# A change to a kernel

A Trainium2 kernel in raw Bass. Each change is traced through the code before it is run; then its result is given, and at the end why.

## The inputs

From the reference program:

~~~python
D_MODEL = 1024
BATCH = 1
SEQ = 256
DEPTH = 2
N_MIXERS = 3
GRID_W = 64
Q_BLOCK = 128
EPS = 1e-6
D_FF = 2816
FFN_RES = 0.5
DIFF_HEAD_DIM = 64
DIFF_HEADS = D_MODEL // (2 * DIFF_HEAD_DIM)
ROPE_THETA = 500000.0
ROPE_DIMS = DIFF_HEAD_DIM // 4
NA_HEAD_DIM = 64
NA_HEADS = D_MODEL // NA_HEAD_DIM
NA_WIN_H = 8
NA_WIN_W = 16
GQA_HEAD_DIM = 64
GQA_Q_HEADS = D_MODEL // GQA_HEAD_DIM
GQA_KV_HEADS = GQA_Q_HEADS // 4
AXIAL_THETA = 10000.0
N_A = len(range(0, DEPTH, N_MIXERS))
N_B = len(range(1, DEPTH, N_MIXERS))
N_C = len(range(2, DEPTH, N_MIXERS))
DEPTH_2 = 1
HEAD_DIM = 64
N_MOBA_HEADS = 8
N_FOX_HEADS = 8
MOBA_WIDTH = N_MOBA_HEADS * HEAD_DIM
FOX_WIDTH = N_FOX_HEADS * HEAD_DIM
MOBA_BLOCK = 256
MOBA_TOPK = 3
Q_CHUNK = 128
ROPE_DIM = HEAD_DIM // 4
D_FF_2 = 11 * D_MODEL // 4
CONV_WIDTH = 3
NORM_EPS = 1e-6
N_BRANCH = 2
NEG_INF = -1e30
IN_SPLITS = (MOBA_WIDTH, MOBA_WIDTH, MOBA_WIDTH, FOX_WIDTH, FOX_WIDTH, FOX_WIDTH, N_FOX_HEADS, N_BRANCH * D_MODEL)
def setup_inputs(seed=0):
    out = dict(first_inputs(seed))
    for name, value in second_inputs(seed + 1).items():
        if name != "x":
            out[name + "_2"] = value
    return out
def setup_inputs(seed=0):
    import zlib
    import numpy as np
    out = dict(_drawn_inputs(seed))
    spreads = {}
    factors = {'attn_norm_g_2': 8.0,
     'b_forget_2': 8.0,
     'b_gate_2': 5.538,
     'moba_q_norm_g_2': 8.0,
     'moba_k_norm_g_2': 8.0,
     'fox_q_norm_g_2': 8.0,
     'fox_k_norm_g_2': 8.0,
     'ffn_norm_g_2': 6.829,
     'ffn_conv_b_2': 8.0}
    for name, (base, spread) in spreads.items():
        noise = np.random.default_rng([zlib.crc32(name.encode()), seed]).standard_normal(out[name].shape)
        drawn = base * np.exp(spread * noise) if base else spread * noise
        out[name] = __import__('jax').numpy.asarray(drawn.astype(out[name].dtype))
    for name, factor in factors.items():
        out[name] = (out[name] * factor).astype(out[name].dtype)
    return out
~~~

## The kernel

This version passes the check below. Parts that the changes do not touch are left out, as marked.

~~~python
from contextlib import ExitStack
import concourse.bass as bass
from concourse import mybir
F32 = mybir.dt.float32
F32R = mybir.dt.float32r
ALU = mybir.AluOpType
ACT = mybir.ActivationFunctionType
AX_X = mybir.AxisListType.X
P = 128
S = 256
NT = S // P
D = 1024
KT = D // P
# ... lines 14 to 19 left out
UP = KT // 2
# ... lines 21 to 24 left out
GR = S // GW
NAH = 16
MASKED = -1e30
TAPS = 3
NAP = 16
SPLIT = (0, 1, 3, 4, 5, 7, 8, 11)
XB = [sum(8 if q in SPLIT else 4 for q in range(r)) for r in range(12)]
C_ID, C_ROPE, C_WIN, C_CAUS, C_TRI, C_FLIP, C_HEAD, C_END = 0, 128, 192, 256, 384, 896, 1024, 1032
B_ATTN, B_FFN, B_SUB, B_CONV, B_END = 0, 8, 16, 17, 17 + 4 * 22
def build(nc, x, norm_g, ffn1_wg, ffn1_wu, ffn1_wd, ffn2_wg, ffn2_wu, ffn2_wd, diff_w_in, diff_w_out,
# ... lines 35 to 37 left out
          ffn_conv_b_2, w_ffn_down_2, const_pack, out):
    ctx = ExitStack()
    with ctx:
        def sb(name, shape, dt=F32):
            return ctx.enter_context(nc.sbuf_tensor(name, shape, dt))
        def sem(name):
            return ctx.enter_context(nc.semaphore(name))
# ... lines 45 to 48 left out
        xhi = sb("xhi", [P, KT, S], F32R)
        xlo = sb("xlo", [P, KT, S], F32R)
        thi = sb("thi", [P, 2, S], F32R)
        tlo = sb("tlo", [P, 2, S], F32R)
        qkv = sb("qkv", [P, NT, 3 * D])
        qT = sb("qT", [P, KT, S])
        kT = sb("kT", [P, KT, S])
        osb = sb("osb", [P, NT, D])
        kT1 = osb[:].rearrange("p t (k s) -> p (t k) s", s=S)
        sqa = sb("sqa", [P, D])
        aux = sb("aux", [P, 8192])
        gpost = sb("gpost", [P, D])
        ex = sb("ex", [P, 3, 2, S])
        aT = sb("aT", [P, 2, 4, P])
        cst = sb("cst", [P, C_END])
        rowsA = sqa[0:96, 0:P]
        rowsB = sqa[0:B_END, P:2 * P]
        o_sb = qkv[:, :, 0:D]
        gA = sb("gA", [P, 96])
        gB = sb("gB", [P, B_END])
        qkg = sb("qkg", [P, 4, HD])
        lamv = sb("lamv", [P, 4, HD])
        lamp = sb("lamp", [P, 2, HD])
        lam = sb("lam", [P, 8])
        nh = sb("nh", [P, 32])
        ssx = sb("ssx", [P, NT])
        rx = sb("rx", [P, NT])
        ssy = sb("ssy", [P, NT, 2])
        ry = sb("ry", [P, NT])
        sso = sb("sso", [P, NT, 32])
        ro = sb("ro", [P, NT, 32])
        nmx = sb("nmx", [P, 2, 2])
        rs = sb("rs", [P, NT, 16])
        ri = sb("ri", [P, NT, 16])
        wf = sb("wf", [P, KT, 8])
        wfx = sb("wfx", [P, KT, 16], F32R)
        bfg = sb("bfg", [P, 8])
        lf = sb("lf", [P, 3, NT, 8])
        lf4 = aux[:, 6144:6144 + NT * P].rearrange("p (t c) -> p t c", t=NT)
        cB = aux[:, 6144 + S:6144 + 2 * S]
        cH = thi[:, 0]
        cL = thi[:, 1]
        cR = [(xhi, xlo)[hd // 4][:, UP + hd % 4] for hd in range(8)]
        wgt = sb("wgt", [P, 2])
        cw = sb("cw", [P, 4, 2])
        ident = cst[:, C_ID:C_ID + P]
        rope = cst[:, C_ROPE:C_ROPE + 64].rearrange("p (t c) -> p t c", t=NT)
        win = cst[:, C_WIN:C_WIN + GW]
        flip = cst[:, C_FLIP:C_FLIP + P]
        caus = cst[:, C_CAUS:C_CAUS + P]
        tri = cst[:, C_TRI:C_TRI + 2 * S].rearrange("p (t c) -> p t c", t=NT)
        silu = qkv[:, 0, 0:512].rearrange("p (t c) -> p t c", t=NT)
        hs = qkv[:, 0, 512:1024].rearrange("p (t c) -> p t c", t=NT)
        ug = qkv[:, 0, 1024:2048].rearrange("p (t c) -> p t c", t=NT)
        cv0 = qkv[:, 1, 0:512].rearrange("p (f c) -> p f c", f=2)
        cv1 = qkv[:, 1, 512:1024].rearrange("p (f c) -> p f c", f=2)
        cv2 = qkv[:, 1, 1024:1536].rearrange("p (f c) -> p f c", f=2)
        nab = aux[:, :].rearrange("p (t h c) -> p t h c", t=NT, h=NAH)
        gates = aux[:, 0:4096].rearrange("p (t c) -> p t c", t=NT)
        bgate = aux[:, 4096:6144]
        head_row = cst[:, C_HEAD:C_HEAD + 8]
        sq4 = [sqa[:]] + [qT[:, 4 * i:4 * i + 4, :].rearrange("p k c -> p (k c)") for i in range(2)] + [sqa[:]]
        thiB, tloB = xhi[:, KT - 2:KT], xlo[:, KT - 2:KT]
        junk = ex[:].rearrange("p a b c -> p (a b c)")[:, 0:D]
        pad = qT[0:120, :, :].rearrange("p k c -> p (k c)")[:, 0:254].rearrange("p (a c) -> p a c", a=2)
        ps = ctx.enter_context(nc.psum_tensor("ps", [P, 8, 512], F32))
        Y, Z = 0, 4
        scratch = nc.dram_tensor("rpb_scratch", (240, 127), F32, kind="Internal").ap()
        s_dma = [sem(f"unit_landed{i}") for i in range(RING)]
        s_hi = sem("hi_done")
        s_lo = sem("lo_done")
        s_used = sem("unit_used")
        s_cst = sem("ident_landed")
        s_cst2 = sem("consts_landed")
# ... lines 123 to 129 stand in the diff
        s_gp = sem("post_gain_landed")
        s_src = sem("xt_source_ready")
        s_tr = sem("xt_transposed")
        s_xh = sem("xt_hi")
        s_xl = sem("xt_lo")
        s_ssx = sem("pre_norm_sum")
        s_rx = sem("pre_norm_rstd")
        s_si = sem("silu_done")
        s_hc = sem("hidden_ready")
        s_ht = sem("hidden_transposed")
        s_hth = sem("hidden_hi")
        s_htl = sem("hidden_lo")
        s_ssy = sem("post_norm_sum")
        s_ry = sem("post_norm_rstd")
        s_qa = sem("chunk_evac_act")
        s_qv = sem("chunk_evac_dve")
        s_qr = sem("qkv_ready")
        s_qt = sem("qk_transposed")
        s_qta = sem("qT_ready")
        s_ktv = sem("kT_ready")
        s_kta = sem("kT1_ready")
        s_kz = sem("kT_rest_zero")
        s_sc = sem("scores_done")
        s_mx = sem("max_done")
        s_ex = sem("exp_done")
        s_a = sem("probs_ready")
        s_at = sem("probs_transposed")
        s_ate = sem("probsT_ready")
        s_pv = sem("pv_done")
        s_sq = sem("head_squares")
        s_ss = sem("head_sums")
        s_ro = sem("head_rstd")
        s_v = sem("dve_step")
        s_p = sem("pool_step")
        s_pad = sem("pad_set")
        s_rp = sem("rpb_landed")
        s_scr = sem("scratch_written")
        s_nab = sem("bias_landed")
        s_nar = sem("bias_ready")
        s_lam = sem("lambda_landed")
        s_lsum = sem("lambda_sums")
        s_lexp = sem("lambda_exp")
        s_b2 = sem("block2_small_landed")
        s_aux2 = sem("block2_aux_landed")
        s_wf = sem("forget_weights_landed")
        s_wfh = sem("forget_hi")
        s_wfl = sem("forget_lo")
        s_fz = sem("forget_logits")
        s_fe = sem("forget_act")
        s_fv = sem("forget_dve")
        s_fc = sem("forget_cumsum")
        s_fh = sem("forget_cumsum_hi")
        s_fr = sem("forget_terms_ready")
        s_one = sem("forget_ones_set")
        s_fcv = sem("forget_rows_ready")
        s_sub = sem("sublayer_gain_ready")
        s_g = sem("gate_logits")
        s_sg = sem("gates_ready")
        s_cw = sem("conv_taps")
        s_ug = sem("up_copied")
        s_ut = sem("up_transposed")
        s_c0 = sem("conv_tap2")
        s_c1 = sem("conv_tap1")
        s_cc = sem("conv_hidden")
        s_t1 = sem("conv_tap1_half")
        s_si2 = sem("conv_silu")
        s_out = sem("out_written")
        block = ctx.enter_context(nc.Block())
        def bank(b, t=0, w=2):
            return ps[:, b:b + w, :].rearrange("p b c -> p (b c)")
        def used(n0):
            return RING + n0 + 1
# ... lines 202 to 208 left out
        def hi(act, n0, it=0):
# ... lines 210 to 214 left out
            nc.scalar.copy(whi[:, s], raw[:, s]).then_inc(s_hi, 1)
        def lo(dve, n0, it=0):
# ... lines 217 to 258 left out
        def turn_half(pe, r, t, b):
# ... lines 260 to 265 left out
            for k in range(4):
                ins = nc.tensor.transpose(turned(t, 4 * b + k), h[:, t, (4 * b + k) * P:(4 * b + k + 1) * P], ident)
# ... lines 268 to 304 left out
        def col_unit(pe, n0, it, j, banks):
            s = slot(n0)
            pe.wait_ge(s_lo, RING + n0 + 1 + RING * it)
            for i in range(2):
                k = 2 * j + i
                last = mm3([ps[:, b] for b in banks], xhi[:, k], xlo[:, k], s, i, k == 0, k == KT - 1)
            last.then_inc(s_used, 1)
        def row_unit(pe, n0, it, ahi, alo, base, start, stop, between=None):
# ... lines 313 to 341 left out
        def keep_warm(pe, count, out_):
            for _ in range(count):
                nc.tensor.matmul(out_, ident, ident, start=True, stop=True)
        def turn_out(pe, r, src, half, base, step, reverse=False):
            for t in range(NT):
                pe.wait_ge(s_src, 4 * (r - 1) + 2 * half + t + 1)
                for k in range(UP):
                    o = ps[:, base + step * t, k * P:(k + 1) * P]
                    a = src[:, t, (UP * half + k) * P:(UP * half + k + 1) * P]
                    ins = nc.tensor.matmul(o, a, flip, start=True, stop=True) if reverse else nc.tensor.transpose(o, a, ident)
# ... lines 352 to 383 left out
        def gainA(layer, j):
            return lambda k: gA[:, (layer * 6 + j) * KT + k:(layer * 6 + j) * KT + k + 1]
# ... lines 386 to 486 left out
        def gate_up(pe, n0, it, units=range(UP)):
# ... lines 488 to 526 left out
        def ffn_pe(pe, f, n0, r, nr, mid=None):
            b = NCH * f
            def hidden_t(c):
                pe.wait_ge(s_hc, 2 * b + 2 * c + 2)
                for j in range(2):
                    for t in range(NT):
                        ins = nc.tensor.transpose(ps[:, Z + 2 + j, t * P:(t + 1) * P],
                                                  hs[:, t, j * P:(j + 1) * P], ident)
                ins.then_inc(s_ht, 1)
            ffn_pe_with(pe, f, n0, r, hidden_t, nr=nr, mid=mid)
        def ffn_act(act, f, n0, r):
# ... lines 538 to 543 left out
            def hidden(c, j):
                if j == 0:
                    act.wait_ge(s_ht, b + c + 1)
                if isinstance(c, int) and c == LAST:
                    nc.scalar.copy(thiB[:, j], ps[:, Z + 2 + j, 0:S]).then_inc(s_hth, 1)
                    return
                rows_used(act, n0, c, j)
                nc.scalar.copy(thi[:, j], ps[:, Z + 2 + j, 0:S]).then_inc(s_hth, 1)
# ... lines 552 to 609 left out
        def proj_sp(sp, n0, w, cols=(0, 1)):
            part_sp(sp, n0, w, cols)
            for j in range(UP, KT):
# ... lines 613 to 664 left out
        def qk_turn(pe, m, kind, which):
            for bk in range(4):
                if which == 1:
                    pe.wait_ge(s_qta, 4 * m + bk + 1)
                for p in (2 * bk, 2 * bk + 1):
                    c0 = qk_cols(kind, p)[which]
                    for t in range(NT):
# ... lines 672 to 675 left out
                        else:
                            ins = nc.tensor.transpose(o, a, ident)
# ... lines 678 to 683 left out
        def kT_act(act, m):
            for bk in range(4):
                act.wait_ge(s_qt, 8 * m + 4 + bk + 1)
                nc.scalar.copy(kT1[HD:P, 2 * bk:2 * bk + 2, :].rearrange("p k c -> p (k c)"),
# ... lines 688 to 695 left out
        def attn_pe(pe, m, kind, between):
# ... lines 697 to 721 left out
            def turn(i):
# ... lines 723 to 732 left out
                for c in range(1 if kind == "diff" else 2):
                    for st in range(keys(kind, t)):
                        ins = nc.tensor.transpose(ps[:, Y + 1 + 2 * (i % 2), (2 * c + st) * P:(2 * c + st + 1) * P],
                                                  ex[:, i % NEX, c, st * P:(st + 1) * P], ident)
# ... lines 737 to 761 left out
        def attn_act(act, m, kind, between):
# ... lines 763 to 773 left out
            for i in range(NTASK + 2):
                between(i)
                if i >= 2:
# ... lines 777 to 784 left out
                    nc.scalar.copy(dst[:, 0:n, 0:k], src[:, 0:n, 0:k]).then_inc(s_ate, 1)
# ... lines 786 to 800 left out
        def attn_dve(dve, steps, m, kind, between):
# ... lines 802 to 827 left out
            for i in range(NTASK + 1):
                between(i)
                if i in (6, 7) and kind == "b2":
# ... lines 831 to 833 left out
                    nc.vector.tensor_tensor((xhi, xlo)[i - 6][:, UP:KT], cB.unsqueeze(1).broadcast_to([P, 4, S]),
# ... lines 835 to 895 left out
        def conv_ffn_pe(pe):
            n0 = n["f4"]
            def turn(c):
                pe.wait_ge(s_ug, 2 * c + 2)
                for g in range(2):
                    for j in range(2):
                        for t in range(NT):
                            ins = nc.tensor.transpose(ps[:, Z + 2 + g, j * S + t * P:j * S + (t + 1) * P],
                                                      ug[:, t, g * FC + j * P:g * FC + (j + 1) * P], ident)
                ins.then_inc(s_ut, 1)
            ffn_pe_with(pe, 4, n0, 11, turn, early=True)
        def conv_ffn_act(act):
# ... lines 908 to 921 left out
            def hidden(c, j):
                act.wait_ge(s_cc, 2 * c + j + 1)
                rows_used(act, n0, c, j)
                nc.scalar.copy(thi[:, j], cv2[:, j]).then_inc(s_hth, 1)
# ... lines 926 to 960 left out
                    dve.wait_ge(s_si2, 2 * c + j + 1)
                    nc.vector.tensor_tensor(cv2[:, j], cv1[:, j], ps[:, Z + 2, j * S:(j + 1) * S], ALU.mult).then_inc(s_cc, 1)
            def hidden(c, j):
                dve.wait_ge(s_hth, 2 * b + 2 * c + j + 1)
                nc.vector.tensor_tensor(tlo[:, j], cv2[:, j], thi[:, j].bitcast(F32), ALU.subtract).then_inc(s_htl, 1)
            for j in range(4):
                lo(dve, n0 + RING + j)
            conv(0)
            hidden(0, 0)
            hidden(0, 1)
            def body(it):
                for j in range(4):
                    lo(dve, n0 + RING + 4 + j, it)
                conv(it + 1)
                for j in range(2):
                    hidden(it + 1, j)
                    lo(dve, n0 + RING + 8 + j, it)
            chunks(dve, n0, body)
            add_dve(dve, 8, n0 + 65)
        n = {}
        at = 0
        for name, count in (("f0", 66), ("qkv0", 24), ("out0", 8), ("f1", 66), ("f2", 66), ("qkv1", 24), ("out1", 8),
                            ("f3", 66), ("qkv2", 24), ("gates", 16), ("bra", 4), ("brb", 4), ("out2", 8), ("f4", 66)):
            n[name] = at
            at += count
        N_UNITS = at
        ffn_w = [(ffn1_wg[0], ffn1_wu[0], ffn1_wd[0]), (ffn2_wg[0], ffn2_wu[0], ffn2_wd[0]),
                 (ffn1_wg[1], ffn1_wu[1], ffn1_wd[1]), (ffn2_wg[1], ffn2_wu[1], ffn2_wd[1])]
        POST = [(0, 1), (0, 3), (0, 5), (1, 1), (1, 3), (1, 5)]
        POST_SRC = [4 * r for r in (1, 3, 4, 5, 7, 8)]
        FINAL_SRC = 4 * 12
        def post_gain(sp, q):
            if q >= 1:
                sp.wait_ge(s_src, POST_SRC[q - 1])
            i, j = POST[q]
            sp.dma_start(gpost[:], norm_g[i, j:j + 1, :].broadcast_to([P, D])).then_inc(s_gp, 16)
        @block.sync
        def _(sp):
            sp.dma_start(cst[:, 0:P], const_pack[:, 0:P]).then_inc(s_cst, 16)
            sp.dma_start(h[:, 0, 0:512], x[0, 0:P, 0:512]).then_inc(s_x[0], 16)
            def load_x(j):
                if j == 0:
                    sp.dma_start(h[:, 0, 512:D], x[0, 0:P, 512:D]).then_inc(s_x[1], 16)
                if j == 3:
                    sp.dma_start(h[:, 1], x[0, P:S, :]).then_inc(s_x[2], 16)
            ffn_sp(sp, n["f0"], *ffn_w[0], 0, load_x)
            chunk_sp(sp, n["qkv0"], diff_w_in[0], [512 * c for c in range(6)])
            post_gain(sp, 1)
            proj_sp(sp, n["out0"], diff_w_out[0])
            ffn_sp(sp, n["f1"], *ffn_w[1], 2)
            ffn_sp(sp, n["f2"], *ffn_w[2], 3)
            chunk_sp(sp, n["qkv1"], na_w_in[0], [512 * c for c in range(6)])
            post_gain(sp, 4)
            proj_sp(sp, n["out1"], na_w_out[0])
            ffn_sp(sp, n["f3"], *ffn_w[3], 5)
            chunk_sp(sp, n["qkv2"], w_in_2[0], [512 * c for c in B2_ORDER])
            chunk_sp(sp, n["gates"], w_in_2[0], [3080 + 512 * c for c in range(4)])
            part_sp(sp, n["bra"], w_branch_moba_2[0])
            part_sp(sp, n["brb"], w_branch_fox_2[0])
            proj_sp(sp, n["out2"], w_out_2[0], (1, 0))
            up = w_ffn_up_2[0]
            ffn_sp(sp, n["f4"], up[:, 0:F], up[:, F:2 * F], w_ffn_down_2[0])
            for idx in range(4):
                t, c = idx // 2, slice((idx % 2) * 512, (idx % 2 + 1) * 512)
                sp.wait_ge(s_src, FINAL_SRC - 3 + idx)
                sp.dma_start(out[0, t * P:(t + 1) * P, c], h[:, t, c]).then_inc(s_out, 16)
            sp.wait_ge(s_out, 64)
        @block.gpsimd
        def _(pool):
            steps = Steps(pool, s_p)
            pool.dma_start(rowsB[B_ATTN:B_ATTN + 8], attn_norm_g_2.rearrange("a (k c) -> (a k) c", c=P)).then_inc(s_rowsB, 16)
            pool.dma_start(rowsB[B_FFN:B_FFN + 8], ffn_norm_g_2.rearrange("a (k c) -> (a k) c", c=P)).then_inc(s_rowsB, 16)
# ... lines 1033 to 1042 stand in the diff
            pool.wait_ge(s_rp, 16)
            pool.dma_start(scratch.rearrange("(p a) c -> p a c", a=2), pad).then_inc(s_scr, 16)
            pool.wait_ge(s_scr, 16)
            for r in range(GR):
                t, half = r // 2, r % 2
                for kr in range(GR):
                    src = bass.AP(scratch.tensor, (7 - r + kr) * 127, [[1, GW], [15 * 127, NAH], [1, GW]])
                    dst = nab[half * GW:(half + 1) * GW, t, :, kr * GW:(kr + 1) * GW]
                    if kr % 2 == 0:
                        pool.wait_ge(s_ht, (r * GR + kr) // 2 + 1)
                    pool.dma_start(dst, src).then_inc(s_nab, 16)
            pool.dma_start(lamv[:].rearrange("p a c -> p (a c)"), diff_lambda.rearrange("a b c -> a (b c)").broadcast_to([P, 4 * HD])).then_inc(s_lam, 16)
            for i, g in enumerate((moba_q_norm_g_2, moba_k_norm_g_2, fox_q_norm_g_2, fox_k_norm_g_2)):
                pool.dma_start(qkg[:, i], g.broadcast_to([P, HD])).then_inc(s_b2, 16)
            pool.dma_start(bfg[:], b_forget_2.broadcast_to([P, 8])).then_inc(s_b2, 16)
            pool.dma_start(wf[:], w_in_2[0, :, 3072:3080].rearrange("(k p) c -> p k c", p=P)).then_inc(s_wf, 16)
            post_pool(pool, steps, 0, 0.5)
            pre_pool(pool, steps, 1)
            zero_pool(pool, 0, 1)
            for g in range(4):
                pool.wait_ge(s_ss, g + 1)
                c = slice(4 * (g // 2), 4 * (g // 2) + 4)
                rstd(steps, ro[:, g % 2, c], sso[:, g % 2, c], P).then_inc(s_ro, 1)
            post_pool(pool, steps, 1, 1.0)
            pre_pool(pool, steps, 2)
            pool.wait_ge(s_nab, 16 * GR * GR)
            pool.wait_ge(s_cst2, 16)
            for i in range(NAP):
                t, rows = i // (NAP // NT), NAH * GR * NT // NAP
                pool.wait_ge(s_used, used(n["f1"] + 3 * i))
                v = nab[:, t].rearrange("p h (r c) -> p (h r) c", r=GR)[:, rows * (i % (NAP // NT)):rows * (i % (NAP // NT) + 1)]
                nc.gpsimd.tensor_tensor(v, v, win.unsqueeze(1).broadcast_to([P, rows, GW]), ALU.add).then_inc(s_nar, 1)
            post_pool(pool, steps, 2, 0.5)
            pre_pool(pool, steps, 3)
            post_pool(pool, steps, 3, 0.5)
            pre_pool(pool, steps, 4)
            zero_pool(pool, 1, 4)
            post_pool(pool, steps, 4, 1.0)
            pre_pool(pool, steps, 5)
            post_pool(pool, steps, 5, 0.5)
            pool.dma_start(bgate, b_gate_2.rearrange("a b c -> a (b c)").broadcast_to([P, 2 * D])).then_inc(s_aux2, 16)
            pre_pool(pool, steps, 6)
            zero_pool(pool, 2, 6)
            nc.gpsimd.memset(lf4, 0.0).then_inc(s_one, 1)
            pool.wait_ge(s_one, 1)
            nc.gpsimd.memset(cL[HD:P].bitcast(F32), 1.0).then_inc(s_one, 1)
            pool.wait_ge(s_one, 2)
            nc.gpsimd.memset(cB[0:HD], 1.0).then_inc(s_one, 1)
            pool.wait_ge(s_one, 3)
            for t in range(NT):
                pool.wait_ge(s_ss, 4 + 2 * (t + 1))
                rstd(steps, ro[:, t], sso[:, t], HD).then_inc(s_ro, 1)
# ... lines 1095 to 1103 stand in the diff
            hi(act, 1)
            split_act(act, 0, gainA(0, 0), 0, 1)
            hi(act, 2)
            hi(act, 3)
# ... lines 1108 to 1113 stand in the diff
            hi(act, 4)
            for t in range(NT):
                pre_act(act, 0, t)
            hi(act, 5)
            ffn_act(act, 0, n["f0"], 0)
            post_act(act, 0, 1, n["f0"] + 65, 0.5, 1, gainA(0, 2), 1)
            def qkv_act(m, n0, r):
                for e in range(5):
                    tops_act(act, n0 + UP * e)
                    evac_act(act, m, n0, e, r, IN_ORDER)
                if m == 0:
                    act.wait_ge(s_scr, 16)
                qT_act(act, m)
                tops_act(act, n0 + UP * 5, range(1))
                kT_act(act, m)
                def between(i):
                    if i == 10:
                        evac_act(act, m, n0, 5, r, IN_ORDER)
                    if i in (2, 6, 10):
                        hi(act, n0 + UP * 5 + RING + 1 + i // 4)
                    if i == (16 if m == 0 else 14):
                        if m == 0:
                            act.wait_ge(s_sub, 1)
                        out_act(act, r + 1 if m == 0 else 6, 0, Y, 2, gain_sub if m == 0 else 1.0)
                return between
            act.wait_ge(s_lsum, 1)
            nc.scalar.activation(lam[:, 2:4], lam[:, 0:2], ACT.Exp).then_inc(s_lexp, 1)
            attn_act(act, 0, "diff", qkv_act(0, n["qkv0"], 1))
            for j in range(2):
                hi(act, n["out0"] + RING + j)
            out_act(act, 2, 1, Z, 1, gain_sub)
            for j in range(2, 5):
                hi(act, n["out0"] + RING + j)
            post_act(act, 1, 2, n["out0"] + 7, 1.0, 3, gainA(0, 4), 2)
            ffn_act(act, 1, n["f1"], 2)
            post_act(act, 2, 3, n["f1"] + 65, 0.5, 4, gainA(1, 0), 3)
            ffn_act(act, 2, n["f2"], 3)
            post_act(act, 3, 4, n["f2"] + 65, 0.5, 5, gainA(1, 2), 4)
            attn_act(act, 1, "na", qkv_act(1, n["qkv1"], 4))
            for j in range(2):
                hi(act, n["out1"] + RING + j)
            out_act(act, 6, 1, Z, 1)
            for j in range(2, 5):
                hi(act, n["out1"] + RING + j)
            post_act(act, 4, 5, n["out1"] + 7, 1.0, 7, gainA(1, 4), 5)
            ffn_act(act, 3, n["f3"], 5)
            post_act(act, 5, 6, n["f3"] + 65, 0.5, 8, gainB(B_ATTN), 6)
            n0, ng = n["qkv2"], n["gates"]
            act.wait_ge(s_wf, 16)
            nc.scalar.copy(wfx[:, :, 0:8], wf[:]).then_inc(s_wfh, 1)
            for e in range(4):
                tops_act(act, n0 + UP * e)
                evac_act(act, 2, n0, e, 6, B2_ORDER)
            act.wait_ge(s_qa, 16)
            act.wait_ge(s_qv, 16)
            for k in range(4):
                if k == 3:
                    act.wait_ge(s_ss, 5)
                nc.scalar.activation(sq4[k], qkv[:, k // 2, (k % 2) * 1536:(k % 2) * 1536 + D],
                                     ACT.Square).then_inc(s_sq, 1)
            tops_act(act, n0 + UP * 4)
            evac_act(act, 2, n0, 4, 6, B2_ORDER)
            tops_act(act, n0 + UP * 5)
            evac_act(act, 2, n0, 5, 6, B2_ORDER)
            act.wait_ge(s_fv, 2)
            nc.scalar.activation(lf[:, 1], lf[:, 1], ACT.Exp, scale=-1.0).then_inc(s_fe, 1)
            act.wait_ge(s_fe, 1)
            nc.scalar.activation(lf[:, 1], lf[:, 1], ACT.Ln, bias=1.0).then_inc(s_fe, 1)
            tops_act(act, ng)
            act.wait_ge(s_fc, 1)
            nc.scalar.copy(cH, ps[:, Y, 0:S]).then_inc(s_fh, 1)
            tops_act(act, ng + UP)
            qT_act(act, 2)
            tops_act(act, ng + 2 * UP, range(2))
            kT_act(act, 2)
            tops_act(act, ng + 2 * UP, range(2, UP))
            tops_act(act, ng + 3 * UP, range(1))
            nb, no = n["bra"] + RING, n["out2"] + RING
            def between_act(i):
                if i in (2, 3, 5):
                    hi(act, ng + 3 * UP + RING + (i + 1) // 2)
                if i == 14:
                    out_act(act, 9, 0, Y, 2)
                if i == 17:
                    hi(act, nb)
            def sigmoid(g):
                nc.scalar.activation(gates[:, :, g * D:(g + 1) * D], gates[:, :, g * D:(g + 1) * D],
                                     ACT.Sigmoid).then_inc(s_sg, 1)
            attn_act(act, 2, "b2", between_act)
            act.wait_ge(s_g, 8)
            sigmoid(0)
            hi(act, nb + 1)
            out_act(act, 9, 1, Z, 1)
            hi(act, nb + 2)
            hi(act, nb + 3)
            sigmoid(1)
            hi(act, nb + 4)
            hi(act, nb + 5)
            out_act(act, 10, 0, Y, 2)
            hi(act, nb + 6)
            hi(act, nb + 7)
            hi(act, no)
            out_act(act, 10, 1, Z + 2, 1)
            for j in range(1, 6):
                hi(act, no + j)
            split_act(act, 11, gainB(B_FFN), 0, 0)
            next_act(act, 11, gainB(B_FFN), 7, n["out2"] + 7)
            conv_ffn_act(act)
        @block.vector
        def _(dve):
            steps = Steps(dve, s_v)
            dve.sem_inc(s_lo, RING)
            dve.wait_ge(s_gev, 1)
            lo(dve, 0)
            split_dve(dve, 0, gainA(0, 0), 0, 0)
            lo(dve, 1)
            split_dve(dve, 0, gainA(0, 0), 0, 1)
            lo(dve, 2)
            lo(dve, 3)
            for b in range(2):
# ... lines 1234 to 1241 stand in the diff
            def qkv_dve(m, n0, r, rotate):
                for e in range(4):
                    tops_dve(dve, n0 + UP * e)
                    evac_dve(dve, m, n0, e, r, IN_ORDER)
                if rotate:
                    dve.wait_ge(s_qa, 6 * m + 4)
                    dve.wait_ge(s_qv, 6 * m + 4)
                    dve.wait_ge(s_scr, 16)
                    rope_dve(dve, steps, 0, 32)
                tops_dve(dve, n0 + UP * 4)
                evac_dve(dve, m, n0, 4, r, IN_ORDER)
                tops_dve(dve, n0 + UP * 5, range(1))
                kT_dve(dve, m)
                def between(i):
                    if i == 10:
                        evac_dve(dve, m, n0, 5, r, IN_ORDER)
                    if i in (3, 7, 11):
                        lo(dve, n0 + UP * 5 + RING + (i + 1) // 4)
                    if i == (17 if m == 0 else 15):
                        out_dve(dve, r + 1 if m == 0 else 6, 0, Y, 2, gain_sub if m == 0 else 1.0)
                return between
            dve.wait_ge(s_lam, 16)
            steps.done(nc.vector.tensor_tensor(lamp[:], lamv[:].rearrange("p (a b) c -> p a b c", b=2)[:, :, 0],
                                               lamv[:].rearrange("p (a b) c -> p a b c", b=2)[:, :, 1], ALU.mult))
            nc.vector.tensor_reduce(lam[:, 0:2], lamp[:], AX_X, ALU.add).then_inc(s_lsum, 1)
            dve.wait_ge(s_lexp, 1)
            steps.done(nc.vector.tensor_tensor(lam[:, 5:6], lam[:, 3:4], lam[:, 2:3], ALU.subtract))
            steps.done(nc.vector.tensor_scalar(lam[:, 4:5], lam[:, 5:6], -LAM_INIT, None, ALU.add))
# ... lines 1270 to 1275 stand in the diff
            for j in range(1, 5):
                lo(dve, n["out0"] + RING + j)
            post_dve(dve, steps, 1, n["out0"] + 7, 3, gainA(0, 4))
            dve.wait_ge(s_rx, 3)
            ffn_dve(dve, 1, n["f1"])
            post_dve(dve, steps, 2, n["f1"] + 65, 4, gainA(1, 0))
            dve.wait_ge(s_rx, 4)
            ffn_dve(dve, 2, n["f2"])
            post_dve(dve, steps, 3, n["f2"] + 65, 5, gainA(1, 2))
            between = qkv_dve(1, n["qkv1"], 4, False)
            dve.wait_ge(s_nar, NAP)
            attn_dve(dve, steps, 1, "na", between)
            lo(dve, n["out1"] + RING)
            out_dve(dve, 6, 1, Z, 1)
            for j in range(1, 5):
                lo(dve, n["out1"] + RING + j)
            post_dve(dve, steps, 4, n["out1"] + 7, 7, gainA(1, 4))
            dve.wait_ge(s_rx, 6)
            ffn_dve(dve, 3, n["f3"])
            post_dve(dve, steps, 5, n["f3"] + 65, 8, gainB(B_ATTN))
            n0, ng = n["qkv2"], n["gates"]
            dve.wait_ge(s_wfh, 1)
            nc.vector.tensor_tensor(wfx[:, :, 8:16], wf[:], wfx[:, :, 0:8].bitcast(F32), ALU.subtract).then_inc(s_wfl, 1)
            for e in range(4):
                tops_dve(dve, n0 + UP * e)
                evac_dve(dve, 2, n0, e, 6, B2_ORDER)
            def head_scale(t):
                dve.wait_ge(s_ro, 4 + t + 1)
                for half in range(2):
                    v = qkv[:, t, half * 1536:half * 1536 + D].rearrange("p (g c) -> p g c", c=HD)
                    steps.done(nc.vector.tensor_tensor(
                        v, v, ro[:, t, half * 16:(half + 1) * 16].unsqueeze(2).broadcast_to([P, 16, HD]), ALU.mult))
                    for w in range(2):
                        vv = v[:, 8 * w:8 * w + 8]
                        steps.done(nc.vector.tensor_tensor(
                            vv, vv, qkg[:, 2 * half + w].unsqueeze(1).broadcast_to([P, 8, HD]), ALU.mult))
            def gate_logits(c):
                dve.wait_ge(s_used, used(ng + UP * c + 3))
                for t in range(NT):
                    nc.vector.scalar_tensor_tensor(out=gates[:, t, c * 512:(c + 1) * 512],
                                                   in0=ps[:, Z + 2 * (c % 2) + t], scalar=rx[:, t:t + 1],
                                                   in1=bgate[:, c * 512:(c + 1) * 512], op0=ALU.mult,
                                                   op1=ALU.add).then_inc(s_g, 1)
            for k in range(4):
                dve.wait_ge(s_sq, 4 + k + 1)
                nc.vector.tensor_reduce(sso[:, k // 2, (k % 2) * 16:(k % 2 + 1) * 16],
                                        sq4[k].rearrange("p (g c) -> p g c", c=HD), AX_X, ALU.add).then_inc(s_ss, 1)
            tops_dve(dve, n0 + UP * 4)
            evac_dve(dve, 2, n0, 4, 6, B2_ORDER)
            dve.wait_ge(s_b2, 80)
            head_scale(0)
            tops_dve(dve, n0 + UP * 5)
            evac_dve(dve, 2, n0, 5, 6, B2_ORDER)
            dve.wait_ge(s_fz, 2)
            steps.done(nc.vector.tensor_reduce(lf[:, 1], ps[:, Y, 0:32].rearrange("p (t w c) -> p t c w", t=NT, w=2),
                                               AX_X, ALU.add))
            for t in range(NT):
                steps.done(nc.vector.scalar_tensor_tensor(out=lf[:, 0, t], in0=lf[:, 1, t],
                                                          scalar=rx[:, t:t + 1], in1=bfg[:], op0=ALU.mult, op1=ALU.add))
            nc.vector.tensor_scalar(lf[:, 2], lf[:, 0], 0.0, None, ALU.min).then_inc(s_fv, 1)
            dve.wait_ge(s_fv, 1)
            nc.vector.scalar_tensor_tensor(out=lf[:, 1], in0=lf[:, 2], scalar=-2.0, in1=lf[:, 0],
                                           op0=ALU.mult, op1=ALU.add).then_inc(s_fv, 1)
            head_scale(1)
            dve.wait_ge(s_fe, 2)
            dve.wait_ge(s_one, 3)
            nc.vector.tensor_tensor(lf4.rearrange("p t (g c) -> p t g c", g=4)[:, :, :, 0:8],
                                    lf[:, 2].unsqueeze(2).broadcast_to([P, NT, 4, 8]),
                                    lf[:, 1].unsqueeze(2).broadcast_to([P, NT, 4, 8]), ALU.subtract).then_inc(s_fv, 1)
            tops_dve(dve, ng)
            dve.wait_ge(s_aux2, 16)
            gate_logits(0)
            rope_dve(dve, steps, 0, 16)
            dve.wait_ge(s_fh, 1)
            steps.done(nc.vector.tensor_copy(cL[0:32], cH[0:32].bitcast(F32)))
            steps.done(nc.vector.tensor_tensor(cL[32:64], ps[32:64, Y, 0:S], cH[32:64].bitcast(F32), ALU.subtract))
            steps.done(nc.vector.tensor_scalar(cB[64:96], cH[64:96].bitcast(F32), -1.0, None, ALU.mult))
            nc.vector.tensor_tensor(cB[96:128], cH[96:128].bitcast(F32), ps[96:128, Y, 0:S], ALU.subtract).then_inc(s_fcv, 1)
            tops_dve(dve, ng + UP)
            gate_logits(1)
            tops_dve(dve, ng + 2 * UP, range(2))
            kT_dve(dve, 2)
            tops_dve(dve, ng + 2 * UP, range(2, 3))
            gate_logits(2)
            tops_dve(dve, ng + 2 * UP, range(3, UP))
            nb = n["bra"] + RING
            def between_dve(i):
                if i in (1, 3, 4, 9):
                    lo(dve, ng + 3 * UP + RING + (1, 3, 4, 9).index(i))
                if i == 5:
                    gate_logits(3)
                if i == 15:
                    out_dve(dve, 9, 0, Y, 2)
            def merged(half):
                for t in range(NT):
                    idx, c = 2 * half + t, slice(half * 512, (half + 1) * 512)
                    dve.wait_ge(s_used, used(n["brb"] + 2 * half + 1))
                    if idx >= 2:
                        dve.wait_ge(s_src, 36 + idx - 1)
                    steps.done(nc.vector.tensor_tensor(sqa[:, t * 512:(t + 1) * 512], gates[:, t, D + c.start:D + c.stop],
                                                       ps[:, (Z if half else Z + 2) + t], ALU.mult))
                    nc.vector.tensor_tensor(osb[:, t, c], osb[:, t, c], sqa[:, t * 512:(t + 1) * 512], ALU.add).then_inc(s_src, 1)
            attn_dve(dve, steps, 2, "b2", between_dve)
            lo(dve, nb)
            out_dve(dve, 9, 1, Z, 1)
            lo(dve, nb + 1)
            dve.wait_ge(s_used, used(n["bra"] + 3))
            dve.wait_ge(s_sg, 1)
            for t in range(NT):
                steps.done(nc.vector.tensor_tensor(osb[:, t], gates[:, t, 0:D], bank(Y + 2 * t), ALU.mult))
            lo(dve, nb + 2)
            lo(dve, nb + 3)
            dve.wait_ge(s_sg, 2)
            merged(0)
            lo(dve, nb + 4)
            out_dve(dve, 10, 0, Y, 2)
            lo(dve, nb + 5)
            merged(1)
            lo(dve, nb + 6)
            out_dve(dve, 10, 1, Z + 2, 1)
            lo(dve, nb + 7)
            for j in range(6):
                lo(dve, n["out2"] + RING + j)
            add_dve(dve, 7, n["out2"] + 7)
            split_dve(dve, 11, gainB(B_FFN), 0, 0)
            next_dve(dve, 11, gainB(B_FFN), n["out2"] + 7)
            conv_ffn_dve(dve, steps)
        @block.tensor
        def _(pe):
            pe.sem_inc(s_used, RING)
# ... lines 1406 to 1414 stand in the diff
            ffn_pe(pe, 0, n["f0"], 0, 1, turn_rows)
            def qkv_pe(m, n0, r, kind):
                first_chunk(pe, n0, r)
                for e in range(1, 5):
                    chunk_pe(pe, m, n0, e, range(UP))
                if kind == "diff":
                    pe.wait_ge(s_qr, 1)
                    pe.wait_ge(s_cst2, 16)
                pe.wait_ge(s_qa, 6 * m + 4)
                pe.wait_ge(s_qv, 6 * m + 4)
                qk_turn(pe, m, kind, 0)
                chunk_pe(pe, m, n0, 5, range(1))
                qk_turn(pe, m, kind, 1)
                no, xr = n0 + 24, r + 1
                def between(i):
                    if i == 1:
                        chunk_pe(pe, m, n0, 5, range(1, 2))
                    if i in (3, 5, 7, 9):
                        last_chunk_half(pe, n0 + UP * 5 + (i + 1) // 4 + 1, (i + 1) // 4 + 1, (i - 3) // 2 % 2)
                    if kind == "diff":
                        if i == 15:
                            turn_out(pe, xr, o_sb, 0, Y, 2)
                        if i == 18:
                            part_unit(pe, no, xr, 0, 0, (Y, Y + 2))
                    else:
                        if i == 13:
                            turn_out(pe, xr, o_sb, 0, Y, 2, True)
                        if i in (16, 17):
                            part_unit(pe, no, xr, 0, 0, (Y, Y + 2), (i - 16,))
                        if i == 18:
                            part_unit(pe, no, xr, 1, 0, (Y, Y + 2))
                return between
            def last_chunk_half(pe, n0, j, i):
                s = slot(n0)
                pe.wait_ge(s_lo, RING + n0 + 1)
                last = mm3([ps[:, Z + 2], ps[:, Z + 3]], xhi[:, 2 * j + i], xlo[:, 2 * j + i], s, i, False, j == UP - 1 and i == 1)
                if i == 1:
                    last.then_inc(s_used, 1)
            attn_pe(pe, 0, "diff", qkv_pe(0, n["qkv0"], 1, "diff"))
            part_unit(pe, n["out0"], 2, 1, 0, (Y, Y + 2))
            part_unit(pe, n["out0"], 2, 2, 0, (Y + 1, Y + 3))
            turn_out(pe, 2, o_sb, 1, Z, 1)
            part_unit(pe, n["out0"], 2, 3, 0, (Y + 1, Y + 3))
            end_rows(pe, n["out0"], 2, 3)
            ffn_pe(pe, 1, n["f1"], 3, 4)
            ffn_pe(pe, 2, n["f2"], 4, 5)
            attn_pe(pe, 1, "na", qkv_pe(1, n["qkv1"], 5, "na"))
            part_unit(pe, n["out1"], 6, 2, 0, (Y + 1, Y + 3))
            turn_out(pe, 6, o_sb, 1, Z, 1, True)
            part_unit(pe, n["out1"], 6, 3, 0, (Y + 1, Y + 3))
            end_rows(pe, n["out1"], 6, 7)
            ffn_pe(pe, 3, n["f3"], 7, 8)
            n0, ng = n["qkv2"], n["gates"]
            def gate_pe(c, units):
                if c < 2:
                    pe.wait_ge(s_qa, 17 + c)
                    pe.wait_ge(s_qv, 17 + c)
                else:
                    pe.wait_ge(s_g, 2 * (c - 1))
                for j in units:
                    col_unit(pe, ng + UP * c + j, 0, j, [Z + 2 * (c % 2), Z + 2 * (c % 2) + 1])
            def forget_logits(t):
                c = slice(t * P, (t + 1) * P)
                o = ps[:, Y, t * 16:t * 16 + 16]
                for k in range(KT):
                    nc.tensor.matmul(o, xhi[:, k, c], wfx[:, k], start=k == 0, stop=False)
                    ins = nc.tensor.matmul(o, xlo[:, k, c], wfx[:, k], start=False, stop=k == KT - 1)
                ins.then_inc(s_fz, 1)
            first_chunk(pe, n0, 8)
            for e in range(1, 4):
                chunk_pe(pe, 2, n0, e, range(UP))
            pe.wait_ge(s_wfl, 1)
# ... lines 1487 to 1550 left out
_INS = ['x', 'norm_g', 'ffn1_wg', 'ffn1_wu', 'ffn1_wd', 'ffn2_wg', 'ffn2_wu', 'ffn2_wd', 'diff_w_in', 'diff_w_out',
# ... lines 1552 to 1556 left out
def kernel(**inputs):
# ... lines 1558 to 1564 left out
    given.append(("const_pack", constants()))
# ... lines 1566 to 1575 left out
~~~

## The check

Each version is built for the chip and then run in the instruction-level simulator with its race detector on. The run must end, and the outputs must be finite and agree with the reference within bounds. A version can fail by a data race, a semaphore race, a deadlock, NaN or inf, wrong values, a read of memory that it has not written, or a refusal by the build. The simulator fills memory that was never written with NaN and refuses most reads of bytes that still belong to an earlier tile.

## Change 1, to the kernel above

~~~diff
--- before.py
+++ after.py
@@ -123,7 +123,8 @@
         s_rowsB = sem("rowsB_landed")
         s_yt = sem("y_bank_done")
         s_x = [sem(f"x_landed{i}") for i in range(3)]
-        s_rows = sem("rows_landed")
+        s_rows = sem("first_rows_landed")
+        s_rowsA = sem("other_rows_landed")
         s_nh = sem("half_exponent_set")
         s_gT = sem("gains_transposed")
         s_gev = sem("gains_ready")
@@ -1033,10 +1034,10 @@
             pool.dma_start(rowsB[B_SUB:B_SUB + 1], diff_subln).then_inc(s_rowsB, 16)
             pool.dma_start(rowsB[B_CONV:B_CONV + 66], ffn_conv_w_2.rearrange("a j (k c) -> (a j k) c", c=P)).then_inc(s_rowsB, 16)
             pool.dma_start(rowsB[B_CONV + 66:B_CONV + 88], ffn_conv_b_2.rearrange("a (k c) -> (a k) c", c=P)).then_inc(s_rowsB, 16)
-            pool.dma_start(cst[:, P:], const_pack[:, P:]).then_inc(s_cst2, 16)
             nc.gpsimd.memset(nh[:], -0.5).then_inc(s_nh, 1)
             pool.wait_ge(s_nh, 1)
             pre_pool(pool, steps, 0)
+            pool.dma_start(cst[:, P:], const_pack[:, P:]).then_inc(s_cst2, 16)
             nc.gpsimd.memset(pad, MASKED).then_inc(s_pad, 1)
             pool.wait_ge(s_pad, 1)
             pool.dma_start(pad[:, :, 48:79], na_rpb[0].rearrange("h d c -> (h d) c").rearrange("(p a) c -> p a c", a=2)).then_inc(s_rp, 16)
@@ -1095,9 +1096,11 @@
             pre_pool(pool, steps, 7)
         @block.scalar
         def _(act):
-            act.dma_start(rowsA, norm_g.rearrange("i j (k c) -> (i j k) c", c=P)).then_inc(s_rows, 16)
+            rows = norm_g.rearrange("i j (k c) -> (i j k) c", c=P)
+            act.dma_start(rowsA[0:KT], rows[0:KT]).then_inc(s_rows, 16)
+            act.dma_start(rowsA[KT:], rows[KT:]).then_inc(s_rowsA, 16)
             act.wait_ge(s_gT, 1)
-            nc.scalar.copy(gA[:], ps[:, Y + 2, 0:96]).then_inc(s_gev, 1)
+            nc.scalar.copy(gA[:, 0:KT], ps[:, Y + 2, 0:KT]).then_inc(s_gev, 1)
             act.wait_ge(s_gev, 1)
             split_act(act, 0, gainA(0, 0), 0, 0)
             hi(act, 0)
@@ -1108,6 +1111,7 @@
             split_act(act, 0, gainA(0, 0), 1, 0)
             split_act(act, 0, gainA(0, 0), 1, 1)
             act.wait_ge(s_gT, 2)
+            nc.scalar.copy(gA[:, KT:], ps[:, Y + 2, KT:96])
             nc.scalar.copy(gB[:], ps[:, Y + 2, P:P + B_END]).then_inc(s_gev, 1)
             for s in s_x:
                 act.wait_ge(s, 16)
@@ -1234,8 +1238,7 @@
                 split_dve(dve, 0, gainA(0, 0), 1, b)
             for i in range(4, RING):
                 lo(dve, i)
-            dve.wait_ge(s_cst, 16)
-            dve.wait_ge(s_cst2, 16)
+            dve.wait_ge(s_gev, 2)
             dve.wait_ge(s_rx, 1)
             ffn_dve(dve, 0, n["f0"])
             post_dve(dve, steps, 0, n["f0"] + 65, 1, gainA(0, 2))
@@ -1270,6 +1273,7 @@
             dve.wait_ge(s_gev, 2)
             nc.vector.tensor_scalar(gB[:, B_SUB:B_SUB + 1], gB[:, B_SUB:B_SUB + 1], 1.0 - LAM_INIT, None,
                                     ALU.mult).then_inc(s_sub, 1)
+            dve.wait_ge(s_cst2, 16)
             attn_dve(dve, steps, 0, "diff", qkv_dve(0, n["qkv0"], 1, True))
             lo(dve, n["out0"] + RING)
             out_dve(dve, 2, 1, Z, 1, gain_sub)
@@ -1406,9 +1410,11 @@
             pe.wait_ge(s_cst, 16)
             keep_warm(pe, 5, ps[:, Y + 3, 0:P])
             pe.wait_ge(s_rows, 16)
-            nc.tensor.transpose(ps[:, Y + 2, 0:96], rowsA, ident[0:96, 0:96]).then_inc(s_gT, 1)
+            nc.tensor.transpose(ps[:, Y + 2, 0:KT], rowsA[0:KT], ident[0:KT, 0:KT]).then_inc(s_gT, 1)
             def turn_rows():
                 pe.wait_ge(s_rowsB, 80)
+                pe.wait_ge(s_rowsA, 16)
+                nc.tensor.transpose(ps[:, Y + 2, 0:96], rowsA, ident[0:96, 0:96])
                 nc.tensor.transpose(ps[:, Y + 2, P:P + B_END], rowsB, ident[0:B_END, 0:B_END]).then_inc(s_gT, 1)
             turn_half(pe, 0, 0, 0)
             keep_warm(pe, 8, ps[:, Y + 3, 0:P])
~~~

### Trace

1. Hunks in order.
 - Semaphores: `s_rows` gets a new label, and `s_rowsA` is new.
 - Pool: the DMA of `cst[:, P:]` (`s_cst2`) moves behind `pre_pool(pool, steps, 0)`.
 - ACT start: the `rowsA` load splits into rows 0–7 (`s_rows`) and rows 8–95 (`s_rowsA`). The first gain copy shrinks to `gA[:, 0:KT]`.
 - ACT after `s_gT` 2: a new copy of `gA[:, KT:]` with no increment, then the `gB` copy with `s_gev`.
 - DVE before `ffn_dve(dve, 0, ...)`: waits on `s_cst` and `s_cst2` become `s_gev` 2.
 - DVE before `attn_dve(..., 0, "diff", ...)`: a new wait on `s_cst2` 16.
 - PE: the first transpose covers 8 rows. `turn_rows` waits for `s_rowsA`, transposes all 96 rows into bank Y+2 columns 0–95, then rowsB into columns 128–232.

2. Semaphores. `s_rowsA` has one incrementer, one DMA of +16, and one wait at 16. `s_rows` likewise. The two loads are in flight together but do not share a semaphore, so neither wait can be met by the other's partial engine completions, which the Trainium skill's DMA page warns about. One more semaphore on a printed list of roughly a hundred plus RING stays below the 256 on the core, of which some are reserved.

3. Shapes of the split load. `norm_g` rearranged is 2·6·8 = 96 rows of 128. `rows[0:8]` goes to partitions 0–7 and `rows[8:96]` to partitions 8–95 of `sqa[:, 0:128]`. Row k of the first eight is layer 0, j = 0, block k, so `gainA(0, 0)(k)` is column k, 0–7. The first `split_act` and `split_dve` calls all use `gainA(0, 0)`, so they touch only columns the first copy filled.

4. First transpose: input [8, 128], identity `ident[0:8, 0:8]`, output [128, 8] in bank 2. All start at partition 0 and all are F32, as the 96-row form was. `pe.wait_ge(s_cst, 16)` and `pe.wait_ge(s_rows, 16)` stand in front. ACT waits `s_gT` 1, copies columns 0–7, raises `s_gev` to 1, and waits for it itself. DVE has `dve.wait_ge(s_gev, 1)`. No column is read unwritten here.

5. Second transpose: does it read rows not yet landed? Partitions 0–7 were awaited earlier by the same queue through `s_rows`; partitions 8–95 by `pe.wait_ge(s_rowsA, 16)`. rowsB has five DMAs, 80, unchanged.

6. Does that transpose overwrite columns 0–7 of bank 2 while ACT still copies them? The first ACT copy raises `s_gev` 1 before any `split_act` or `lo`. `col_unit` on PE has `pe.wait_ge(s_lo, RING + n0 + 1 + ...)`, and `lo(dve, 0)` comes after `dve.wait_ge(s_gev, 1)`. So once PE has passed any gate/up unit, the copy is finished. Where `mid` is called lies in a left-out body. The printed ACT stream puts `act.wait_ge(s_gT, 2)` after all four splits and `hi(act, 3)`, which fits a call behind the four units of chunk 0. The old rowsB transpose already wrote this same bank at that point, and a bank conflict goes by bank and quadrant rather than columns, so the new write needs no order the old one did not.

7. Does anything overwrite rowsA, now read later than before? It shares `sqa` with rowsB, which also had to survive until `s_gT` 2. The printed writers of `sqa` (the `sq4` squares, `merged`) come far later. ACT's work after `s_gT` 2 is behind both reads, since matmuls finish in program order and the increment sits on the second transpose.

8. The two transposes write the same bank from the same engine, disjoint columns, with no accumulation group between them. A cleared written-bit does not remove data, so the 0–95 result survives the rowsB transpose's clear.

9. The copy of `gA[:, KT:]` has no increment. Who reads columns 8–95 first, and behind what? On DVE, `post_dve(dve, steps, 0, ..., gainA(0, 2))` follows the new `dve.wait_ge(s_gev, 2)`. That increment rides on the `gB` copy issued just after on the same engine; the Trainium skill's PSUM page calls the ScalarE queue strict FIFO, so the earlier copy retires before the later one. The skill does not spell out how a race detector credits an earlier unmarked instruction; this is the remaining doubt.

10. On ACT itself, `post_act(act, 0, 1, ..., gainA(0, 2), 1)` reads columns 16–23 with no printed wait for `s_gev` 2. Does its own earlier write reach it? The Trainium skill says same-engine read-after-write needs a semaphore. Chain: DVE waits `s_gev` 2 before `ffn_dve(0)`; DVE's hidden product feeds `s_hc`; PE has `pe.wait_ge(s_hc, 2 * b + 2 * c + 2)` before raising `s_ht`; ACT has `act.wait_ge(s_ht, b + c + 1)` in `hidden`, inside `ffn_act(act, 0, ...)`, before `post_act`. So ACT's reads are ordered after the second copy.

11. Could PE reuse bank 2 before the new copy reads columns 8–95? Down-projection accumulation needs hidden rows made by ACT's `thi` copies, which come later on ACT than both gain copies and are reached through `s_hth`. The `gB` copy needed the same protection, and the new copy sits in front of it.

12. Removed waits. Which DVE instruction uses `cst`? `rope` is used by `rope_dve` inside `qkv_dve`. That call is evaluated as an argument of `attn_dve`, and `dve.wait_ge(s_cst2, 16)` is the statement before it, so the wait is emitted before `rope_dve`. `s_cst` guards `ident`, used on PE after its own wait. No printed line of the first FFN on DVE names a constant. Pool waits `s_cst2` before `win`; PE waits `s_cst2` in `qkv_pe` for "diff".

13. Moved constant DMA: a cycle? It is issued after `pre_pool(0)`, which needs ACT's `pre_act`, which follows `s_gT` 2, which needs PE's rowsA, rowsB and the first units. None of these printed steps waits for `s_cst2`. The DVE wait that would have closed a cycle (DVE at `s_cst2` before the first FFN) has gone, and even it did not feed `pre_pool(0)`. PE's wait is after the whole first FFN.

14. Does `s_gev` 2 before `ffn_dve(0)` add a cycle? The next line, `dve.wait_ge(s_rx, 1)`, already needed `pre_act` on ACT, which comes after the `gB` copy. So DVE was already behind that point; no new edge closes a loop.

15. Weighing: every column of `gA` is written before its first read, and values are unchanged. The riskiest new access is ACT's own read of `gA[:, 16:24]` in `post_act`, ordered behind the second copy through `s_hc` and `s_ht`. Left over is a small doubt about the unmarked copy and the unseen place of `mid`. The forecast is a pass.

Verdict before the run: it passes the check (chance of passing: 85 in 100).

### Result

The version passed the check. It also gave the right result on a Trainium2 chip.

## Why change 1 passed

A near version failed with a semaphore race:

~~~text
SemaphoreRace: PE (I-4545) waits for semaphore $116 rows_landed >= 16, which can be met by Activation (I-1148) (incremented it to 16) and also by Activation (I-1149) (incremented it to 32): on hardware the wait may pass after either.
~~~

From that version to this one:

~~~diff
--- before.py
+++ after.py
@@ -124,5 +124,6 @@
         s_yt = sem("y_bank_done")
         s_x = [sem(f"x_landed{i}") for i in range(3)]
-        s_rows = sem("rows_landed")
+        s_rows = sem("first_rows_landed")
+        s_rowsA = sem("other_rows_landed")
         s_nh = sem("half_exponent_set")
         s_gT = sem("gains_transposed")
@@ -1098,5 +1099,5 @@
             rows = norm_g.rearrange("i j (k c) -> (i j k) c", c=P)
             act.dma_start(rowsA[0:KT], rows[0:KT]).then_inc(s_rows, 16)
-            act.dma_start(rowsA[KT:], rows[KT:]).then_inc(s_rows, 16)
+            act.dma_start(rowsA[KT:], rows[KT:]).then_inc(s_rowsA, 16)
             act.wait_ge(s_gT, 1)
             nc.scalar.copy(gA[:, 0:KT], ps[:, Y + 2, 0:KT]).then_inc(s_gev, 1)
@@ -1413,5 +1414,5 @@
             def turn_rows():
                 pe.wait_ge(s_rowsB, 80)
-                pe.wait_ge(s_rows, 32)
+                pe.wait_ge(s_rowsA, 16)
                 nc.tensor.transpose(ps[:, Y + 2, 0:96], rowsA, ident[0:96, 0:96])
                 nc.tensor.transpose(ps[:, Y + 2, P:P + B_END], rowsB, ident[0:B_END, 0:B_END]).then_inc(s_gT, 1)
~~~

The place easiest to break is the split load. Two DMAs from ACT, `rows[0:KT]` and `rows[KT:]`, are in flight together, and PE transposes `rowsA[0:KT]` after `pe.wait_ge(s_rows, 16)`.

In the near version both loads increment `s_rows`. The message says PE's wait for `rows_landed >= 16` can be met by I-1148 or by I-1149, very likely those two loads. The DMA page gives the rule: each engine's completion adds to the semaphore on its own, so with two DMAs on one semaphore the count can be reached before the first has fully landed. PE could then read `rowsA[0:KT]` too early. The checker stopped at the wait; a stale read on a chip was not run.

Here the second load carries `.then_inc(s_rowsA, 16)` and `turn_rows` waits with `pe.wait_ge(s_rowsA, 16)`. Only the first load can raise `s_rows` to 16, so the small transpose is safe. The full transpose comes later on PE, after both waits.

The trace in hindsight. The forecast was right. Step 2 decided it: one incrementer per semaphore, so neither wait can be met by the other load.

Two side statements are false.
- Step 2: "roughly a hundred plus RING" should be 82 plus RING after the change, counting `s_x` as three.
- Step 13: the old DVE wait "would have closed a cycle" is wrong: the four splits and the `lo` calls up to RING precede it on DVE, and, as the same step adds, it did not feed `pre_pool(0)`.

Steps 6, 10 and 11 lean on left-out bodies (`ffn_pe_with`, `ffn_dve`). The result settles step 9's doubt about the unmarked `gA` copy for the checker, and the reported chip run was right too.

To carry over. When one DMA load is split in two so that a reader can start on the first part, check that the parts do not share a semaphore while both are in flight, since a wait for the first part's count can be met by the second's increments.
